# Seven-product down projection rescheduled across engines, plus reordered start-up of norms and weight splitting

A Trainium2 kernel in raw Bass, reviewed for correctness before it was run.

## The reference

~~~python
import math
import jax, jax.numpy as jnp
from jax import lax
import numpy as np
D_MODEL = 1024
BATCH = 1
SEQ = 256
DEPTH = 2
DEC_BATCH = 1
DEC_SEQ = 512
PAST_LEN = 128
GRID_W = 64
HEAD_DIM = 64
AXIAL_DIM = HEAD_DIM // 2
GQA_HEADS = 8
GQA_KV_HEADS = 2
GQA_GROUP = GQA_HEADS // GQA_KV_HEADS
DIFF_HEADS = 4
DIFF_V_DIM = 2 * HEAD_DIM
GQA_Q = GQA_HEADS * HEAD_DIM
GQA_KV = GQA_KV_HEADS * HEAD_DIM
DIFF_QK = DIFF_HEADS * 2 * HEAD_DIM
DIFF_V = DIFF_HEADS * DIFF_V_DIM
MIX_WIDTH = GQA_Q + DIFF_V
IN_WIDTH = GQA_Q + 2 * GQA_KV + 2 * DIFF_QK + DIFF_V
SPLITS = (GQA_Q, GQA_Q + GQA_KV, GQA_Q + 2 * GQA_KV, GQA_Q + 2 * GQA_KV + DIFF_QK, GQA_Q + 2 * GQA_KV + 2 * DIFF_QK)
D_FF = ((8 * D_MODEL + 3 * 256 - 1) // (3 * 256)) * 256
ROPE_THETA = 10000.0
Q_BLOCK = 128
NORM_EPS = 1e-6
DIFF_NORM_EPS = 1e-5
kernel_name = "hybrid_gqa_axial_diffattn_encoder"
def rms_norm(x, g, eps):
    xf = x.astype(jnp.float32)
    y = xf * lax.rsqrt(jnp.mean(xf * xf, axis=-1, keepdims=True) + eps)
    return (y * g.astype(jnp.float32)).astype(x.dtype)
def rope_angles(pos, dim):
    inv = ROPE_THETA ** (-jnp.arange(0, dim, 2, dtype=jnp.float32) / dim)
    ang = pos.astype(jnp.float32)[:, None] * inv[None, :]
    return jnp.cos(ang), jnp.sin(ang)
def apply_rope(x, cos, sin):
    half = x.shape[-1] // 2
    shp = (1, x.shape[1]) + (1,) * (x.ndim - 3) + (half,)
    c = cos.reshape(shp).astype(x.dtype)
    s = sin.reshape(shp).astype(x.dtype)
    x1, x2 = x[..., :half], x[..., half:]
    return jnp.concatenate([x1 * c - x2 * s, x1 * s + x2 * c], axis=-1)
def to_blocks(a):
    B, S = a.shape[:2]
    return jnp.moveaxis(a.reshape((B, S // Q_BLOCK, Q_BLOCK) + a.shape[2:]), 1, 0)
def from_blocks(o):
    o = jnp.moveaxis(o, 0, 1)
    return o.reshape((o.shape[0], o.shape[1] * o.shape[2]) + o.shape[3:])
def gqa_attention(q, k, v):
    scale = HEAD_DIM ** -0.5
    def block(qb):
        s = jnp.einsum('bqkgd,bskd->bkgqs', qb, k).astype(jnp.float32) * scale
        p = jax.nn.softmax(s, axis=-1).astype(v.dtype)
        return jnp.einsum('bkgqs,bskd->bqkgd', p, v)
    return from_blocks(lax.map(block, to_blocks(q)))
def diff_attention(q1, q2, k1, k2, v, lam):
    scale = HEAD_DIM ** -0.5
    def block(qs):
        q1b, q2b = qs
        s1 = jnp.einsum('bqhd,bshd->bhqs', q1b, k1).astype(jnp.float32) * scale
        s2 = jnp.einsum('bqhd,bshd->bhqs', q2b, k2).astype(jnp.float32) * scale
        p = (jax.nn.softmax(s1, axis=-1) - lam * jax.nn.softmax(s2, axis=-1)).astype(v.dtype)
        return jnp.einsum('bhqs,bshe->bqhe', p, v)
    return from_blocks(lax.map(block, (to_blocks(q1), to_blocks(q2))))
def encoder_layer(x, layer_idx, axial_cs, seq_cs, w_in, w_out, attn_norm, gqa_q_norm, gqa_k_norm,
                  lq1, lk1, lq2, lk2, diff_sub_norm, ffn_norm, w_gate_up, w_down):
    B, S, _ = x.shape
    (row_c, row_s, col_c, col_s) = axial_cs
    (t_c, t_s) = seq_cs
    h = rms_norm(x, attn_norm, NORM_EPS)
    proj = h @ w_in
    q_g, k_g, v_g, q_d, k_d, v_d = jnp.split(proj, SPLITS, axis=-1)
    q_g = rms_norm(q_g.reshape(B, S, GQA_HEADS, HEAD_DIM), gqa_q_norm, NORM_EPS)
    k_g = rms_norm(k_g.reshape(B, S, GQA_KV_HEADS, HEAD_DIM), gqa_k_norm, NORM_EPS)
    v_g = v_g.reshape(B, S, GQA_KV_HEADS, HEAD_DIM)
    def axial(a):
        return jnp.concatenate([apply_rope(a[..., :AXIAL_DIM], row_c, row_s),
                                apply_rope(a[..., AXIAL_DIM:], col_c, col_s)], axis=-1)
    q_g = axial(q_g).reshape(B, S, GQA_KV_HEADS, GQA_GROUP, HEAD_DIM)
    k_g = axial(k_g)
    o_g = gqa_attention(q_g, k_g, v_g).reshape(B, S, GQA_Q)
    q_d = apply_rope(q_d.reshape(B, S, DIFF_HEADS, 2, HEAD_DIM), t_c, t_s)
    k_d = apply_rope(k_d.reshape(B, S, DIFF_HEADS, 2, HEAD_DIM), t_c, t_s)
    v_d = v_d.reshape(B, S, DIFF_HEADS, DIFF_V_DIM)
    lambda_init = 0.8 - 0.6 * math.exp(-0.3 * layer_idx)
    lam = (jnp.exp(jnp.sum(lq1.astype(jnp.float32) * lk1.astype(jnp.float32)))
           - jnp.exp(jnp.sum(lq2.astype(jnp.float32) * lk2.astype(jnp.float32))) + lambda_init)
    o_d = diff_attention(q_d[..., 0, :], q_d[..., 1, :], k_d[..., 0, :], k_d[..., 1, :], v_d, lam)
    o_d = (rms_norm(o_d, diff_sub_norm, DIFF_NORM_EPS) * (1.0 - lambda_init)).reshape(B, S, DIFF_V)
    x = x + jnp.concatenate([o_g, o_d], axis=-1) @ w_out
    h = rms_norm(x, ffn_norm, NORM_EPS)
    gate, up = jnp.split(h @ w_gate_up, 2, axis=-1)
    return x + (jax.nn.silu(gate) * up) @ w_down
def encoder_trunk(x, w_in, w_out, attn_norm, gqa_q_norm, gqa_k_norm, diff_lambda_q1, diff_lambda_k1,
                  diff_lambda_q2, diff_lambda_k2, diff_sub_norm, ffn_norm, w_gate_up, w_down, final_norm):
    S = x.shape[1]
    rows = S // GRID_W
    row = jnp.repeat(jnp.arange(rows, dtype=jnp.int32), GRID_W)
    col = jnp.tile(jnp.arange(GRID_W, dtype=jnp.int32), rows)
    t = jnp.arange(S, dtype=jnp.int32)
    row_c, row_s = rope_angles(row, AXIAL_DIM)
    col_c, col_s = rope_angles(col, AXIAL_DIM)
    t_c, t_s = rope_angles(t, HEAD_DIM)
    for l in range(DEPTH):
        x = encoder_layer(x, l, (row_c, row_s, col_c, col_s), (t_c, t_s), w_in[l], w_out[l], attn_norm[l],
                          gqa_q_norm[l], gqa_k_norm[l], diff_lambda_q1[l], diff_lambda_k1[l],
                          diff_lambda_q2[l], diff_lambda_k2[l], diff_sub_norm[l], ffn_norm[l],
                          w_gate_up[l], w_down[l])
    return rms_norm(x, final_norm, NORM_EPS)
def setup_inputs(seed: int = 0) -> dict:
    key = jax.random.key(seed)
    ks = jax.random.split(key, 18)
    f32 = jnp.float32
    def gain(k, shape):
        return 1.0 + 0.02 * jax.random.normal(k, shape, f32)
    return {
        "x_prompt": jax.random.normal(ks[0], (BATCH, SEQ, D_MODEL), f32),
        "x_sample": jax.random.normal(ks[1], (DEC_BATCH, DEC_SEQ, D_MODEL), f32),
        "w_in": jax.random.normal(ks[2], (DEPTH, D_MODEL, IN_WIDTH), f32) * D_MODEL ** -0.5,
        "w_out": jax.random.normal(ks[3], (DEPTH, MIX_WIDTH, D_MODEL), f32) * MIX_WIDTH ** -0.5,
        "attn_norm": gain(ks[4], (DEPTH, D_MODEL)),
        "gqa_q_norm": gain(ks[5], (DEPTH, HEAD_DIM)),
        "gqa_k_norm": gain(ks[6], (DEPTH, HEAD_DIM)),
        "diff_lambda_q1": 0.1 * jax.random.normal(ks[7], (DEPTH, HEAD_DIM), f32),
        "diff_lambda_k1": 0.1 * jax.random.normal(ks[8], (DEPTH, HEAD_DIM), f32),
        "diff_lambda_q2": 0.1 * jax.random.normal(ks[9], (DEPTH, HEAD_DIM), f32),
        "diff_lambda_k2": 0.1 * jax.random.normal(ks[10], (DEPTH, HEAD_DIM), f32),
        "diff_sub_norm": gain(ks[11], (DEPTH, DIFF_V_DIM)),
        "ffn_norm": gain(ks[12], (DEPTH, D_MODEL)),
        "w_gate_up": jax.random.normal(ks[13], (DEPTH, D_MODEL, 2 * D_FF), f32) * D_MODEL ** -0.5,
        "w_down": jax.random.normal(ks[14], (DEPTH, D_FF, D_MODEL), f32) * D_FF ** -0.5,
        "final_norm": gain(ks[15], (D_MODEL,)),
    }
def reference(x_prompt, x_sample, w_in, w_out, attn_norm, gqa_q_norm, gqa_k_norm, diff_lambda_q1,
              diff_lambda_k1, diff_lambda_q2, diff_lambda_k2, diff_sub_norm, ffn_norm, w_gate_up, w_down,
              final_norm):
    y_prompt = encoder_trunk(x_prompt, w_in, w_out, attn_norm, gqa_q_norm, gqa_k_norm, diff_lambda_q1,
                             diff_lambda_k1, diff_lambda_q2, diff_lambda_k2, diff_sub_norm, ffn_norm,
                             w_gate_up, w_down, final_norm)
    y_sample = encoder_trunk(x_sample, w_in, w_out, attn_norm, gqa_q_norm, gqa_k_norm, diff_lambda_q1,
                             diff_lambda_k1, diff_lambda_q2, diff_lambda_k2, diff_sub_norm, ffn_norm,
                             w_gate_up, w_down, final_norm)
    return (y_prompt, y_sample)
_drawn_inputs = setup_inputs
def setup_inputs(seed=0):
    import zlib
    import numpy as np
    out = dict(_drawn_inputs(seed))
    spreads = {}
    factors = {'gqa_q_norm': 8.0,
     'gqa_k_norm': 8.0,
     'diff_lambda_q2': 4.136,
     'diff_sub_norm': 3.656,
     'ffn_norm': 3.2,
     'final_norm': 2.842}
    for name, (base, spread) in spreads.items():
        noise = np.random.default_rng([zlib.crc32(name.encode()), seed]).standard_normal(out[name].shape)
        drawn = base * np.exp(spread * noise) if base else spread * noise
        out[name] = __import__('jax').numpy.asarray(drawn.astype(out[name].dtype))
    for name, factor in factors.items():
        out[name] = (out[name] * factor).astype(out[name].dtype)
    return out
~~~

## The kernel before

This version passed the check below.

Parts that the change does not touch are left out, as marked.

~~~python
import concourse.bass as bass
from concourse import mybir
from contextlib import ExitStack
F32 = mybir.dt.float32
F32R = mybir.dt.float32r
BF16 = mybir.dt.bfloat16
F16 = mybir.dt.float16
ALU = mybir.AluOpType
ACT = mybir.ActivationFunctionType
AX = mybir.AxisListType
P = 128
D = 1024
KT = D // P
T_PROMPT, T_SAMPLE = 2, 4
T = T_PROMPT + T_SAMPLE
TOK = T * P
HALF_TOK = TOK // 2
L = 2
HD = 64
DIFF_V = 512
FF = 2816
FT = FF // P
EPS, SUB_EPS = 1e-6, 1e-5
PAIRS = 8
COLS = 512
PROJ = [(512, 256, 4, 2), (0, 512, 2, 8), (768, 512, 2, 8), (1280, 512, 2, 8), (1792, 512, 2, 0)]
G_KV, G_Q, G_DQ, G_DK, G_DV = range(5)
FIRST_BLOCK = [8, 0, 4, 10]
N_BLOCKS = [2, 4, 4, 4]
CHUNKS_IN = sum(KT // k for _, _, k, _ in PROJ)
CHUNKS_OUT = 2 * KT // 2
CHUNKS = CHUNKS_IN + CHUNKS_OUT
SPLIT_CHUNKS = CHUNKS_IN + 6
OUT_R = 4
ORDER = [0, 1, 3, 4, 2, 5]
POS = {_t: _i for _i, _t in enumerate(ORDER)}
OUT_UNITS = [(0, 0), (1, 0), (0, 1), (1, 1), (3, 0), (3, 1), (4, 0), (4, 1), (2, 0), (2, 1), (5, 1), (5, 0)]
ROW_DONE = {_t: max(_u for _u, _v in enumerate(OUT_UNITS) if _v[0] == _t) for _t in range(6)}
STEPS = PAIRS * 6
GROUPED = PAIRS // 2 * 6
RAW = 2
SPLIT = 2
assert CHUNKS % RAW == 0
GROUPS = [2, 4, 4, 4, 4, 4]
FIRST = [sum(GROUPS[:_g]) for _g in range(len(GROUPS))]
LAST_G = len(GROUPS) - 1
assert sum(GROUPS) == FT
GROUP = 4
SEVEN = [_g for _g in range(LAST_G) if GROUPS[_g] == 4]
PLAIN = [_j for _g in range(len(GROUPS)) if _g not in SEVEN for _j in range(FIRST[_g], FIRST[_g] + GROUPS[_g])]
DOWN_X, DOWN_W = [6, 7, 5], [2, 3, 4]
QUARTER = [(0, 0), (1, 1), (0, 1), (0, 1), (1, 1), (0, 0), (1, 0)]
B11, B12, B22, B21 = range(4)
T1, T2, T3, T4 = range(4)
RING = 8
RING_SLOT = [4, 5, 6, 7, 0, 1, 2, 3]
BANK_X, BANK_Y, BANK_Z = (0, 3), (1, 4), (2, 5)
DOWN_BANK = [6, 7, 2, 5, 3, 4]
LAST_BANK = [0, 1, 2, 5, 3, 4]
# ... lines 60 to 82 left out
def down_operand(g, c, k):
    n = GROUPS[g]
    first = stage_start(FT) + 3 if g == LAST_G else stage_start(FIRST[g + 1]) + 7
    return first + c * n + k
def seven_operand(g, i, k):
    return stage_start(FIRST[g + 1]) + 7 + 2 * i + k
def slots(j):
# ... lines 90 to 92 left out
OPERANDS = OUT_R + 7 * FT + sum(width(_g) for _g in range(len(GROUPS)))
# ... lines 94 to 109 left out
LOADS = [[] for _ in range(5)]
DOWN_BUFFER = {B22: 4, B11: 0, B12: 1, B21: 4}
# ... lines 112 to 121 left out
SOURCE = {}
# ... lines 123 to 131 left out
DOWN_MADE = {}
# ... lines 133 to 140 left out
    for _c in range(2):
        for _k in range(0 if _g in SEVEN else _n):
            _i = _c * _n // 2 + _k // 2
            SOURCE[down_operand(_g, _c, _k)] = (down_slot(_g, _i), ("down", _g, _i), _k % 2 * COLS, None)
assert sorted(SOURCE) == list(range(OUT_R, OPERANDS))
USED_AT = []
for _r in range(down_operand(LAST_G, 0, 0)):
    _last = any(_r == down_operand(_g, _c, _n - 1) for _g, _n in enumerate(GROUPS) if _g not in SEVEN for _c in range(2))
    _seven = any(_r == seven_operand(_g, _i, 1) for _g in SEVEN for _i in range(7))
    USED_AT.append((USED_AT[-1] if USED_AT else 0) + (T if _last else 3 if _seven else 0 if _r == OUT_R - 1 else 1))
ADDED_AT = [4 * T + sum(21 if _h in SEVEN else 2 * T for _h in range(_g)) for _g in range(len(GROUPS) + 1)]
FIRST_AT = {PRODUCT_1[_j] + (2 if group_before(_j - 1) in SEVEN else 0): _j for _j in range(2, FT)}
LAST_USED = [(0, 3), (1, 1)]
A11, A12, S1, S2, S3, A22, S4 = range(7)
BLOCKS = [(A11, 0), (A12, 0), (A11, 1), (A12, 1), (S1, 0), (A22, 0), (S2, 0), (S3, 0), (S4, 0), (A22, 1), (S1, 1),
          (S2, 1), (A11, 2), (A12, 2), (S3, 1), (S4, 1), (S1, 2), (A22, 2), (S2, 2), (S3, 2), (S4, 2)]
EVENT = {_b: _e for _e, _b in enumerate(BLOCKS)}
OUT_BANKS = 5
BLOCK_BANK = [5 + _e % 3 if _e < 15 else 6 + _e % 2 for _e in range(len(BLOCKS))]
BLOCK_BEFORE = [max([_i for _i in range(_e) if BLOCK_BANK[_i] == BLOCK_BANK[_e]], default=None) for _e in range(len(BLOCKS))]
# ... lines 161 to 165 left out
BLOCK_AT = {b: max(e for e, (bb, _) in enumerate(BLOCKS) if bb == b) for b in range(7)}
P_SCALE = 2.0 ** 14
MAP_SCALE = 2.0 ** 6
def seq_of(t):
    return (0, T_PROMPT * P, t) if t < T_PROMPT else (T_PROMPT * P, T_SAMPLE * P, t - T_PROMPT)
def build(nc, x_prompt, x_sample, w_in, w_out, gqa_q_norm, gqa_k_norm, lam_vectors, sub_gains, gains, w_gate_up,
          w_down, ident_c, rope_c, laminit_c, y_prompt, y_sample):
    ctx = ExitStack()
    with ctx:
        def sb(name, shape, dt=F32, where=ctx):
            return where.enter_context(nc.sbuf_tensor(name, shape, dt))
        class Signal:
            def __init__(self, name, per, credit=0):
                self.sem = ctx.enter_context(nc.semaphore(name))
# ... lines 180 to 296 left out
        bank = ctx.enter_context(nc.psum_tensor("bank", [P, 8, 512], F32))
        BANK_T = 6
        BANK_PT, BANK_O, BANK_M = 4, 6, 7
        BANK_FILL = 7
# ... lines 301 to 393 left out
        USED = {}
# ... lines 395 to 430 left out
        PARTS = (slice(0, T_PROMPT * P), slice(T_PROMPT * P, TOK))
# ... lines 432 to 442 left out
        def _(sp):
# ... lines 444 to 454 left out
            def load_tile(l, j):
                for u in range(2):
# ... lines 457 to 461 left out
                    elif group_before(j - 1) in SEVEN:
                        g = group_before(j - 1)
                        if u:
                            sp.wait_ge(down_t.sem, down_t.at(l, 4 * SEVEN.index(g) + T4))
                        else:
                            sp.wait_ge(ff_lo.sem, ff_lo.at(l, seven_operand(g, 4, 1)))
                    elif group_before(j - 1) is not None:
                        g = group_before(j - 1)
                        c, kk = divmod(GROUPS[g] - 2 + u, GROUPS[g] // 2)
                        sp.wait_ge(ff_lo.sem, ff_lo.at(l, down_operand(g, c, 2 * kk + 1)))
                    else:
                        sp.wait_ge(ff_lo.sem, ff_lo.at(l, operand(j - 2, 4 if s == slots(j - 2)[0] else 3)))
                    sp.dma_start(raw_of(s)[:, :].rearrange("p (k c) -> p k c", k=KT),
                                 wgu[at(l), :, :, j * P + u * FF:(j + 1) * P + u * FF].rearrange(
                                     "l p k c -> (l p) k c")).then_inc(ff_loaded[s].sem, 16)
            def load_down(l, g):
                n = GROUPS[g]
                f0 = FIRST[g]
                for i in range(n):
                    c, kk = divmod(i, n // 2)
                    s = down_slot(g, i)
                    if i < 2:
                        sp.wait_ge(ff_lo.sem, ff_lo.at(l, operand(FT - 2 if g == LAST_G else f0 + n - 1, 3 if i else 4)))
                    else:
                        sp.wait_ge(ff_lo.sem, ff_lo.at(l, down_operand(g, 0, 0) + (2 * (i - 2) + 1)))
                    sp.dma_start(raw_of(s)[:, :].rearrange("p (k c) -> p k c", k=2),
                                 wdn[at(l), :, f0 + 2 * kk:f0 + 2 * kk + 2, c * COLS:(c + 1) * COLS].rearrange(
                                     "l p k c -> (l p) k c")).then_inc(ff_loaded[s].sem, 16)
            def load_seven(l, g):
                f0 = FIRST[g]
                for b, kk, c in ((B22, 2, 1), (B11, 0, 0), (B12, 0, 1), (B21, 2, 0)):
# ... lines 493 to 495 left out
                    elif b == B22:
                        sp.wait_ge(ff_lo.sem, ff_lo.at(l, seven_operand(g - 1, 6, 1)))
                    elif b == B11:
                        sp.wait_ge(ff_lo.sem, ff_lo.at(l, operand(f0 + 3, 4)))
                    elif b == B12:
                        sp.wait_ge(ff_lo.sem, ff_lo.at(l, operand(f0 + 3, 3)))
                    else:
                        sp.wait_ge(ff_lo.sem, ff_lo.at(l, seven_operand(g, 3, 1)))
                        sp.wait_ge(down_t.sem, down_t.at(l, 4 * SEVEN.index(g) + T3))
                    sp.dma_start(raw_of(s)[:, :].rearrange("p (k c) -> p k c", k=2),
                                 wdn[at(l), :, f0 + kk:f0 + kk + 2, c * COLS:(c + 1) * COLS].rearrange(
# ... lines 507 to 526 left out
            for t in range(T):
                dst = y_prompt[0, t * P:(t + 1) * P, :] if t < T_PROMPT else \
                    y_sample[0, (t - T_PROMPT) * P:(t - T_PROMPT + 1) * P, :]
                sp.wait_ge(h_ready.sem, h_ready.at(L, t))
                sp.dma_start(dst, h_row[:, t % 3, :]).then_inc(y_stored[t % 3].sem, 16)
            for s in range(3):
                sp.wait_ge(y_stored[s].sem, 16 * T // 3)
        @block.gpsimd
        def _(pool):
            def later_loads():
                pool.dma_start(lam_in[:, :, :, :].rearrange("p i l d -> p (i l d)"),
                               row(lam_vectors.rearrange("i l d -> (i l d)"))).then_inc(lam_loaded.sem, 16)
                pool.dma_start(laminit[:, :, :], laminit_c).then_inc(laminit_loaded.sem, 16)
                for i, src in enumerate((gqa_q_norm, gqa_k_norm)):
                    pool.dma_start(qk_gain[:, i, :, :].rearrange("p l d -> p (l d)"),
                                   row(src.rearrange("l d -> (l d)"))).then_inc(const_loaded.sem, 16)
                pool.dma_start(sub_all[:, :], sub_gains).then_inc(const_loaded.sem, 16)
                pool.dma_start(rope[:, :, :, :], rope_c).then_inc(const_loaded.sem, 16)
            pool.memset(neg_half[:, :], -0.5).then_inc(pool_consts.sem, 1)
            pool.memset(eps_col[:, :], EPS).then_inc(pool_consts.sem, 1)
            def inverse_rms(l, e, sums, sums_ready, mean, mean_ready, out, out_ready, eps):
                pool.wait_ge(sums_ready.sem, sums_ready.at(l, e))
                pool.tensor_tensor(mean, sums, eps, ALU.add).then_inc(mean_ready.sem, 1)
                pool.wait_ge(mean_ready.sem, mean_ready.at(l, e))
                pool.tensor_tensor(out, mean, neg_half[:, 0:out.shape[1]], ALU.pow).then_inc(out_ready.sem, 1)
            def row_rms(l, m, t):
                e = T + POS[t] if m else t
                c = slice(t, t + 1)
                inverse_rms(l, e, ss[:, c], ss_done, ms[:, c], ms_done, rstd[:, c], rstd_done, eps_col[:, 0:1])
            def norm(l, m):
                for t in range(T):
                    row_rms(l, m, t)
                    if l == 0 and t == 2:
                        later_loads()
            def third_row(l, p):
                r1, r2 = h_rows[:, p, :], h_rows[:, p + 3, :]
                pool.wait_ge(s12_done.sem, s12_done.at(l, 2 * p + 1))
                pool.tensor_tensor(r2[:, 0:COLS], r2[:, COLS:D], r1[:, 0:COLS], ALU.subtract).then_inc(s34_done.sem, 1)
            def fourth_row(l, p):
                r1 = h_rows[:, p, :]
                pool.wait_ge(block_tr.sem, block_tr.at(l, EVENT[A12, p]))
                pool.tensor_tensor(r1[:, COLS:D], r1[:, COLS:D], r1[:, 0:COLS],
                                   ALU.subtract).then_inc(s34_done.sem, 1)
            def first_combinations(l, j):
                gs, us = slots(j)
                gate, up = raw_of(gs), raw_of(us)
                pool.wait_ge(ff_loaded[us].sem, loaded(l, us, ("up", j)))
                pool.wait_ge(ff_lo.sem, ff_lo.at(l, operand(j, 1)))
                pool.tensor_tensor(gate[:, 0:COLS], up[:, 0:COLS], gate[:, 0:COLS],
                                   ALU.subtract).then_inc(t_done.sem, 1)
                pool.wait_ge(t_done.sem, t_done.at(l, combination(j, 0)))
                pool.tensor_tensor(up[:, 0:COLS], up[:, COLS:2 * COLS], up[:, 0:COLS],
                                   ALU.subtract).then_inc(t_done.sem, 1)
            def second_combinations(l, j):
                gs, us = slots(j)
                gate, up = raw_of(gs), raw_of(us)
                pool.wait_ge(ff_lo.sem, ff_lo.at(l, operand(j, 5)))
                pool.tensor_tensor(gate[:, 0:COLS], up[:, COLS:2 * COLS], gate[:, 0:COLS],
                                   ALU.subtract).then_inc(t_done.sem, 1)
                pool.wait_ge(t_done.sem, t_done.at(l, combination(j, 2)))
                pool.wait_ge(ff_lo.sem, ff_lo.at(l, operand(j, 2)))
                pool.tensor_tensor(gate[:, COLS:2 * COLS], gate[:, COLS:2 * COLS], gate[:, 0:COLS],
                                   ALU.subtract).then_inc(t_done.sem, 1)
            def later_sum(l, g, n):
                e = SEVEN.index(g)
                if n == 0:
                    pool.wait_ge(first_sum.sem, first_sum.at(l, e))
                    out, a, b = act_quarter(1, 0), act_quarter(0, 0), act_quarter(1, 0)
                elif n == 1:
                    pool.wait_ge(part_lo_done.sem, part_lo_done.at(l, 7 * e))
                    pool.wait_ge(later_sums.sem, later_sums.at(l, 3 * e))
                    out, a, b = act_quarter(0, 0), act_sum[:, :, :], act_quarter(0, 0)
                else:
                    pool.wait_ge(part_lo_done.sem, part_lo_done.at(l, 7 * e + 1))
                    pool.wait_ge(later_sums.sem, later_sums.at(l, 3 * e + 1))
                    out, a, b = act_sum[:, :, :], act_quarter(0, 1), act_quarter(0, 0)
                pool.tensor_tensor(out, a, b, ALU.subtract).then_inc(later_sums.sem, 1)
            def split_low(l, p, part, i, b):
                cols = PARTS[part]
                hi, lo = ((q_hi, q_lo), (k_hi, k_lo))[i]
                pool.wait_ge(qk_hi_done.sem, qk_hi_done.at(l, p * 4 + (2 * part + i)))
                pool.tensor_tensor(lo[:, cols], one(qkT[:, at(b), cols]), hi[:, cols].bitcast(F32),
                                   ALU.subtract).then_inc(qk_split.sem, 1)
            def split_both(l, p, part, i, b):
                cols = PARTS[part]
                hi = (q_hi, k_hi)[i]
                pool.wait_ge(scores_done.sem, scores_done.at(l, ((p - 1) * T + (5 if part else 1)) * 2 + 1))
                pool.tensor_copy(hi[:, cols], one(qkT[:, at(b), cols])).then_inc(qk_hi_done.sem, 1)
                split_low(l, p, part, i, b)
            def chunk_low(l, n):
                pool.wait_ge(w_hi_done.sem, w_hi_done.at(l, n))
                pool.tensor_tensor(w_lo[n % SPLIT][:, :], w_raw[n % RAW][:, :], w_hi[n % SPLIT][:, :].bitcast(F32),
                                   ALU.subtract).then_inc(w_lo_done.sem, 1)
            def split_chunk(l, n):
                pool.wait_ge(w_loaded[n % RAW].sem, (l * (CHUNKS // RAW) + n // RAW + 1) * 16)
# ... lines 622 to 625 left out
                c = slice(t, t + 1)
                inverse_rms(l, (p - 4) * T + t, oss[:, c], oss_done, oms[:, c], oms_done, orstd[:, c], orstd_done,
                            eps_row[:, c])
                pool.wait_ge(orstd_done.sem, orstd_done.at(l, (p - 4) * T + t))
                pool.wait_ge(o_taken.sem, o_taken.at(l, (p - 4) * T + t))
                pool.tensor_scalar(mix[:, t, :], mix[:, t, :], orstd[:, c], None, ALU.mult).then_inc(mix_diff.sem, 1)
            pool.wait_ge(pool_consts.sem, 2)
            for l in range(L):
                norm(l, 0)
                pool.wait_ge(h_ready.sem, h_ready.at(l, T - 1))
                pool.dma_start(gain[:, :],
                               row(gains[at(l * 2 + 1), :].rearrange("o c -> (o c)"))).then_inc(gain_loaded.sem, 16)
                for g in range(2):
                    heads = PROJ[g][3]
                    for t in range(T):
                        e = g * T + t
                        b = t % 2
                        if e >= 2:
                            pool.wait_ge(scaled.sem, scaled.at(l, e - 2))
# ... lines 645 to 669 left out
                third_row(l, 1)
                row_rms(l, 1, 2)
                fourth_row(l, 1)
                first_combinations(l, 0)
                row_rms(l, 1, 5)
                first_combinations(l, 1)
                second_combinations(l, 0)
                third_row(l, 2)
                fourth_row(l, 2)
                for g in SEVEN:
                    later_sum(l, g, 0)
                    later_sum(l, g, 1)
                    later_sum(l, g, 2)
                pool.wait_ge(ff_lo.sem, ff_lo.at(l, seven_operand(SEVEN[-1], 6, 1)))
                pool.dma_start(gain[:, :],
                               row(gains[at(l * 2 + 2), :].rearrange("o c -> (o c)"))).then_inc(gain_loaded.sem, 16)
            norm(L, 0)
        @block.scalar
        def _(act):
            def high(l, n0, turn, used, event):
                act.wait_ge(w_loaded[n0 % RAW].sem, (l * (CHUNKS // RAW) + (turn + 1)) * 16)
                if used is not None:
# ... lines 692 to 704 left out
            def operand_high(l, r):
# ... lines 706 to 717 left out
                else:
                    act.wait_ge(ff_used.sem, ff_used.at(l, USED_AT[r - RING] - 1))
                act.activation(ring_of(r)[0], raw_of(s)[:, off:off + COLS], ACT.Copy).then_inc(ff_hi.sem, 1)
            act.dma_start(gain[:, :], row(gains[0, :])).then_inc(first_gain_loaded.sem, 16)
            for t in range(1, 3):
# ... lines 723 to 876 left out
            def exp(l, e, t, h):
                S = seq_of(t)[1]
# ... lines 879 to 937 left out
            for l in range(L):
# ... lines 939 to 984 left out
                for j in range(2, FT - 1):
# ... lines 986 to 992 left out
                    operand_high(l, s + 7)
                    g = group_before(j)
                    if g in SEVEN:
                        operand_high(l, s + 8)
                        part_high(l, g, 0)
                        silu_first(l, j)
                        operand_high(l, s + 9)
                        operand_high(l, s + 10)
                        silu_second(l, j - 1)
                        operand_high(l, s + 11)
                        part_high(l, g, 1)
                        for i in range(12, 15):
                            operand_high(l, s + i)
                        for i in range(1, 6):
                            operand_high(l, s + (13 + 2 * i))
                            part_high(l, g, i + 1)
                            operand_high(l, s + (14 + 2 * i))
                        operand_high(l, s + 25)
                        continue
                    silu_first(l, j)
                    operand_high(l, s + 8)
# ... lines 1014 to 1056 left out
        def _(dve):
            def low(l, n0, n):
                dve.wait_ge(w_hi_done.sem, w_hi_done.at(l, n))
                dve.tensor_tensor(w_lo[n0 % SPLIT][:, :], w_raw[n0 % RAW][:, :], w_hi[n0 % SPLIT][:, :].bitcast(F32),
                                  ALU.subtract).then_inc(w_lo_done.sem, 1)
            def normed_row(l, m, t, free, free_value):
                dve.wait_ge(rstd_done.sem, rstd_done.at(l, T + POS[t] if m else t))
                if free is not None:
                    dve.wait_ge(free.sem, free_value)
                dst = h_rows[:, t, :] if m else h_row[:, t % 3, :]
                dve.scalar_tensor_tensor(dst, x[:, t, :], rstd[:, t:t + 1], gain[:, :], ALU.mult,
                                         ALU.mult).then_inc(h_ready.sem, 1)
            def late_row(l, t):
                if l < L:
                    normed_row(l, 0, t, h_tr, h_tr.at(l, 2 * (t - 3) + 1))
                else:
                    normed_row(l, 0, t, y_stored[t % 3], 16)
            def first_combinations(l, j):
                gs, us = slots(j)
                gate, up = raw_of(gs), raw_of(us)
                dve.wait_ge(ff_loaded[us].sem, loaded(l, us, ("up", j)))
                dve.wait_ge(ff_lo.sem, ff_lo.at(l, operand(j, 1)))
                dve.tensor_tensor(gate[:, 0:COLS], up[:, 0:COLS], gate[:, 0:COLS],
                                   ALU.subtract).then_inc(t_done.sem, 1)
# ... lines 1081 to 1105 left out
            def block_low(l, e):
# ... lines 1107 to 1109 left out
                dve.tensor_tensor(lo, bank[:, BLOCK_BANK[e], :].rearrange("p (k q) -> p k q", q=P), hi.bitcast(F32),
                                  ALU.subtract).then_inc(block_lo.sem, 1)
            def early_rows(l, p):
                r1, r2 = h_rows[:, p, :], h_rows[:, p + 3, :]
# ... lines 1114 to 1116 left out
                dve.wait_ge(block_tr.sem, block_tr.at(l, EVENT[A11, p]))
                dve.tensor_tensor(r1[:, 0:COLS], s1_row(p), r1[:, 0:COLS], ALU.subtract).then_inc(s12_done.sem, 1)
            def gate_first(l, j):
                dve.wait_ge(ff_used.sem, ff_used.at(l, USED_AT[operand(j, 2)] - 1))
                dve.wait_ge(p1_kept.sem, p1_kept.at(l, j))
                dve.tensor_tensor(tile_part(j, 0), tile_part(j, 0), bank[:, BANK_Z[j % 2], 0:HALF_TOK],
                                  ALU.add).then_inc(c11_done.sem, 1)
            def up_second(l, j):
                dve.wait_ge(ff_used.sem, ff_used.at(l, USED_AT[operand(j, 5)] - 1))
                dve.wait_ge(u3_kept.sem, u3_kept.at(l, j))
                dve.tensor_tensor(tile_part(j, 3), tile_part(j, 3), bank[:, BANK_Y[j % 2], 0:HALF_TOK],
                                  ALU.add).then_inc(c22_done.sem, 1)
            def up_first(l, j):
                dve.wait_ge(ff_used.sem, ff_used.at(l, USED_AT[operand(j, 3)] - 1))
                dve.wait_ge(u2_kept.sem, u2_kept.at(l, j))
                dve.tensor_tensor(tile_part(j, 2), tile_part(j, 2), bank[:, BANK_Y[j % 2], 0:HALF_TOK],
# ... lines 1133 to 1139 left out
            def act_low(l, j):
                k = j % GROUP
                dve.wait_ge(actT_hi_done.sem, actT_hi_done.at(l, PLAIN.index(j)))
                dve.tensor_tensor(actT_lo[:, k, :], gate_pair(j), actT_hi[:, k, :].bitcast(F32),
                                  ALU.subtract).then_inc(actT_lo_done.sem, 1)
            def transposed_low(l, t):
                for b in range(2):
# ... lines 1147 to 1149 left out
                    dve.tensor_tensor(hT_lo[dst], bank[:, BANK_T + b, :].rearrange("p (k q) -> p k q", q=P),
                                      hT_hi[dst].bitcast(F32), ALU.subtract).then_inc(hT_lo_done.sem, 1)
            def add_down(l, g, c, t):
                o = down_order(c).index(t)
                dve.wait_ge(ff_used.sem, ff_used.at(l, USED_AT[down_operand(g, c, GROUPS[g] - 1)] - T + o))
                xs = x[:, t, c * COLS:(c + 1) * COLS]
                dve.tensor_tensor(xs, xs, bank[:, DOWN_BANK[t], :], ALU.add).then_inc(x_added.sem, 1)
            def down_combination(l, g, t):
                e = 4 * SEVEN.index(g)
                if t == T1:
                    dve.wait_ge(ff_loaded[1].sem, loaded(l, 1, ("down", g, B12)))
                    dve.wait_ge(ff_lo.sem, ff_lo.at(l, seven_operand(g, 0, 1)))
                    out, a, b = 0, 1, 0
                elif t == T3:
                    dve.wait_ge(down_t.sem, down_t.at(l, e + T1))
                    out, a, b = 1, 4, 1
                elif t == T2:
                    dve.wait_ge(ff_loaded[4].sem, loaded(l, 4, ("down", g, B22)))
                    dve.wait_ge(ff_lo.sem, ff_lo.at(l, seven_operand(g, 1, 1)))
                    out, a, b = 0, 4, 0
                else:
                    dve.wait_ge(ff_lo.sem, ff_lo.at(l, seven_operand(g, 5, 1)))
                    out, a, b = 4, 4, 0
                dve.tensor_tensor(raw_of(out)[:, :], raw_of(a)[:, :], raw_of(b)[:, :],
                                   ALU.subtract).then_inc(down_t.sem, 1)
            def sum_first(l, g):
                dve.wait_ge(act_ready.sem, act_ready.at(l, FIRST[g] + 3))
                dve.tensor_tensor(act_sum[:, :, :], act_quarter(1, 0), act_quarter(1, 1),
                                  ALU.add).then_inc(first_sum.sem, 1)
            def part_low(l, g, i):
                hi = part_hi[:, i % 2, :, :].bitcast(F32)
                dve.wait_ge(part_hi_done.sem, part_hi_done.at(l, 7 * SEVEN.index(g) + i))
                dve.tensor_tensor(part_lo[:, i % 2, :, :], part_source(i), hi, ALU.subtract).then_inc(part_lo_done.sem, 1)
            def add_seven(l, g, i, m):
                half, c = QUARTER[i]
                dve.wait_ge(ff_used.sem, ff_used.at(l, USED_AT[seven_operand(g, i, 1)] - 3 + m))
                if i == 3:
                    dve.wait_ge(x_added.sem, x_added.at(l, seven_added(g, 2, m)))
                xs = x[:, 3 * half + m, c * COLS:(c + 1) * COLS]
                dve.tensor_tensor(xs, xs, bank[:, (DOWN_W if i % 2 else DOWN_X)[m], :], ALU.add).then_inc(x_added.sem, 1)
            def add_last(l, u):
                dve.wait_ge(last_done.sem, last_done.at(l, u))
                c = last_halves(u // 2)[u % 2]
                xs = x[:, u // 2, c * COLS:(c + 1) * COLS]
                dve.tensor_tensor(xs, xs, bank[:, LAST_BANK[u % T], :], ALU.add).then_inc(x_added.sem, 1)
# ... lines 1195 to 1198 left out
            def value_rest(l, g, t):
# ... lines 1200 to 1202 left out
                if e >= 2:
                    dve.wait_ge(v2_done.sem, v2_done.at(l, e - 2))
                dve.tensor_tensor(rest, src, v[0][:, t, cols], ALU.subtract).then_inc(v_rest.sem, 1)
            def third_part(l, g, t):
                e = t if g == G_KV else T + t
                cols, _, rest = value_place(g, t)
                dve.wait_ge(v1_done.sem, v1_done.at(l, e))
                dve.tensor_tensor(v[2][:, t, cols], rest, v[1][:, t, cols], ALU.subtract).then_inc(v2_done.sem, 1)
            def head_sums(l, g, t):
                e = g * T + t
# ... lines 1213 to 1239 left out
            def rotate(l, g, t):
# ... lines 1241 to 1243 left out
                W = heads * HD
# ... lines 1245 to 1272 left out
            def row_max(l, e, t):
                S = seq_of(t)[1]
# ... lines 1275 to 1285 left out
            def combine(l, p, t):
                S = seq_of(t)[1]
# ... lines 1288 to 1372 left out
            def lambdas():
# ... lines 1374 to 1380 left out
                dve.wait_ge(lam_exp_done.sem, 1)
                dve.tensor_tensor(lam_dif[:, :], lam_exp[:, 1, :], lam_exp[:, 0, :], ALU.subtract).then_inc(lam_step.sem, 1)
                dve.wait_ge(lam_step.sem, 3)
                dve.tensor_tensor(lam_dif[:, :], lam_dif[:, :], laminit[:, 0, :], ALU.subtract).then_inc(lam_step.sem, 1)
                dve.wait_ge(lam_step.sem, 4)
                dve.tensor_scalar(lam_s[:, 0, :], lam_dif[:, :], -1.0, 1.0, ALU.mult, ALU.max).then_inc(lam_step.sem, 1)
                dve.wait_ge(lam_step.sem, 5)
                dve.tensor_tensor(lam_s[:, 0, :], lam_s[:, 0, :], lam_dif[:, :], ALU.max).then_inc(lam_step.sem, 1)
                dve.wait_ge(lam_step.sem, 6)
                dve.reciprocal(lam_s[:, 1, :], lam_s[:, 0, :]).then_inc(lam_step.sem, 1)
                dve.wait_ge(lam_step.sem, 7)
            dve.sem_inc(mix_gqa.sem, 2)
            dve.sem_inc(o_taken.sem, 1)
            dve.sem_inc(mixT_lo_done.sem, 1)
            dve.wait_ge(first_gain_loaded.sem, 16)
            for t in range(3):
                normed_row(0, 0, t, None, None)
            for l in range(L):
                if l == 0:
                    transposed_low(l, 0)
                    low(l, 0, 0)
                    late_row(l, 3)
                    transposed_low(l, 1)
                    late_row(l, 4)
                    low(l, 1, 1)
                    transposed_low(l, 2)
                    late_row(l, 5)
                    for t in range(3, T):
                        transposed_low(l, t)
                    lambdas()
                n = 0
                for g, (_, _, k, _) in enumerate(PROJ):
                    for c in range(KT // k):
                        if g == G_KV and c == 0:
                            low(l, 2, 2)
                            n += 1
                            continue
# ... lines 1418 to 1501 left out
                for j in range(2, FT - 1):
# ... lines 1503 to 1508 left out
                    if g in SEVEN:
                        operand_low(l, s + 7)
                        operand_low(l, s + 8)
                        down_combination(l, g, T1)
                        gate_first(l, j)
                        part_low(l, g, 0)
                        operand_low(l, s + 9)
                        operand_low(l, s + 10)
                        down_combination(l, g, T2)
                        up_first(l, j - 1)
                        gated(l, j - 1)
                        sum_first(l, g)
                        operand_low(l, s + 11)
                        part_low(l, g, 1)
                        down_combination(l, g, T3)
                        for i in range(12, 15):
                            operand_low(l, s + i)
                        for i in range(1, 6):
                            add_seven(l, g, i - 1, 0)
                            part_low(l, g, i + 1)
                            add_seven(l, g, i - 1, 1)
                            operand_low(l, s + (13 + 2 * i))
                            add_seven(l, g, i - 1, 2)
                            operand_low(l, s + (14 + 2 * i))
                            if i == 2:
                                down_combination(l, g, T4)
                        for i in (5, 6):
                            for m in range(3):
                                add_seven(l, g, i, m)
                        continue
# ... lines 1539 to 1595 left out
        def _(pe):
            def mm3(out, a_hi, a_lo, b_hi, b_lo, first, last):
                pe.matmul(out, a_hi, b_hi, start=first, stop=False)
                pe.matmul(out, a_hi, b_lo, start=False, stop=False)
# ... lines 1600 to 1752 left out
            for l in range(L):
# ... lines 1754 to 1945 left out
                def down(g):
                    n = GROUPS[g]
                    j = FIRST[g] + n - 1
                    for c in range(2):
                        for k in range(n):
                            r = down_operand(g, c, k)
                            s = (FIRST[g] + k) % GROUP
                            b_hi, b_lo = ring_of(r)
                            pe.wait_ge(ff_lo.sem, ff_lo.at(l, r))
                            if c == 0:
                                pe.wait_ge(actT_lo_done.sem, actT_lo_done.at(l, PLAIN.index(FIRST[g] + k)))
                            for t in down_order(c) if k == n - 1 else range(T):
                                if c == 0 and k == 0:
# ... lines 1959 to 1966 left out
                                rows = slice(t * P, (t + 1) * P)
                                last = mm3(bank[:, DOWN_BANK[t], :], actT_hi[:, s, rows], actT_lo[:, s, rows],
                                           b_hi, b_lo, k == 0, k == n - 1)
                                if k == n - 1 or t == T - 1:
                                    last.then_inc(ff_used.sem, 1)
                def down_seven(g):
                    j = FIRST[g] + 3
                    for i in range(7):
                        pe.wait_ge(part_lo_done.sem, part_lo_done.at(l, 7 * SEVEN.index(g) + i))
                        for k in range(2):
                            r = seven_operand(g, i, k)
                            b_hi, b_lo = ring_of(r)
                            pe.wait_ge(ff_lo.sem, ff_lo.at(l, r))
                            for m in range(3):
                                b = (DOWN_W if i % 2 else DOWN_X)[m]
                                if k == 0:
                                    if i >= 2:
                                        pe.wait_ge(x_added.sem, x_added.at(l, seven_added(g, i - 2, m)))
                                    elif b in (6, 7):
                                        pe.wait_ge(x_added.sem, x_added.at(
                                            l, down_added(0, 1, m) if g == SEVEN[0] else seven_added(g - 1, 6, m)))
                                    elif b == 5:
                                        pe.wait_ge(c11_done.sem, c11_done.at(l, j))
# ... lines 1990 to 2002 left out
                                if k == 1 or m == 2:
                                    last.then_inc(ff_used.sem, 1)
                def last_unit(u):
                    if u == 0:
# ... lines 2007 to 2018 left out
                def last_down(t):
# ... lines 2020 to 2022 left out
                    for i, (c, k) in enumerate(order):
# ... lines 2024 to 2030 left out
                        if t == 0:
                            pe.wait_ge(ff_lo.sem, ff_lo.at(l, r))
                            pe.wait_ge(actT_lo_done.sem, actT_lo_done.at(l, PLAIN.index(FIRST[LAST_G] + k)))
                        last = mm3(out[c], actT_hi[:, s, rows], actT_lo[:, s, rows], b_hi, b_lo, first, end)
                        if end:
# ... lines 2036 to 2081 left out
_INS = ["x_prompt", "x_sample", "w_in", "w_out", "gqa_q_norm", "gqa_k_norm", "lam_vectors", "sub_gains", "gains",
        "w_gate_up", "w_down"]
_OUTS = [(1, T_PROMPT * P, D), (1, T_SAMPLE * P, D)]
# ... lines 2085 to 2102 left out
def kernel(**inputs):
# ... lines 2104 to 2113 left out
    for name, a in [(n, inputs[n]) for n in _INS] + list(_shape_constants().items()):
        a = _np.ascontiguousarray(a)
        arrays[f"in_{name}_dram"] = a
        args.append(nc.dram_tensor(f"in_{name}_dram", a.shape, _mybir.dt.from_np(a.dtype), kind="ExternalInput").ap())
    for i, shape in enumerate(_OUTS):
        args.append(nc.dram_tensor(f"out_{i}_dram", shape, _mybir.dt.float32, kind="ExternalOutput").ap())
# ... lines 2120 to 2123 left out
~~~

## The change

The change moves the three later activation sums of each seven-product group from the GpSimd queue to the Vector queue, next to their consumers. It shifts the combination `T3` and the operand splits to later points in the stage. On TensorE, `down_seven` finishes both `k` halves of one output bank before starting the next, so that `add_seven` can drain banks earlier. At start-up, the low half of the second weight chunk goes to GpSimd, and constant loads and row norms are reordered so that the first transposes and matmuls begin sooner.

~~~diff
--- before.py
+++ after.py
@@ -146,9 +146,10 @@
 USED_AT = []
 for _r in range(down_operand(LAST_G, 0, 0)):
     _last = any(_r == down_operand(_g, _c, _n - 1) for _g, _n in enumerate(GROUPS) if _g not in SEVEN for _c in range(2))
     _seven = any(_r == seven_operand(_g, _i, 1) for _g in SEVEN for _i in range(7))
-    USED_AT.append((USED_AT[-1] if USED_AT else 0) + (T if _last else 3 if _seven else 0 if _r == OUT_R - 1 else 1))
+    _seven0 = any(_r == seven_operand(_g, _i, 0) for _g in SEVEN for _i in range(7))
+    USED_AT.append((USED_AT[-1] if USED_AT else 0) + (T if _last else 1 if _seven else 3 if _seven0 else 0 if _r == OUT_R - 1 else 1))
 ADDED_AT = [4 * T + sum(21 if _h in SEVEN else 2 * T for _h in range(_g)) for _g in range(len(GROUPS) + 1)]
 FIRST_AT = {PRODUCT_1[_j] + (2 if group_before(_j - 1) in SEVEN else 0): _j for _j in range(2, FT)}
 LAST_USED = [(0, 3), (1, 1)]
 A11, A12, S1, S2, S3, A22, S4 = range(7)
@@ -532,12 +533,13 @@
             for s in range(3):
                 sp.wait_ge(y_stored[s].sem, 16 * T // 3)
         @block.gpsimd
         def _(pool):
-            def later_loads():
+            def lambda_loads():
                 pool.dma_start(lam_in[:, :, :, :].rearrange("p i l d -> p (i l d)"),
                                row(lam_vectors.rearrange("i l d -> (i l d)"))).then_inc(lam_loaded.sem, 16)
                 pool.dma_start(laminit[:, :, :], laminit_c).then_inc(laminit_loaded.sem, 16)
+            def later_loads():
                 for i, src in enumerate((gqa_q_norm, gqa_k_norm)):
                     pool.dma_start(qk_gain[:, i, :, :].rearrange("p l d -> p (l d)"),
                                    row(src.rearrange("l d -> (l d)"))).then_inc(const_loaded.sem, 16)
                 pool.dma_start(sub_all[:, :], sub_gains).then_inc(const_loaded.sem, 16)
@@ -555,10 +557,12 @@
                 inverse_rms(l, e, ss[:, c], ss_done, ms[:, c], ms_done, rstd[:, c], rstd_done, eps_col[:, 0:1])
             def norm(l, m):
                 for t in range(T):
                     row_rms(l, m, t)
-                    if l == 0 and t == 2:
-                        later_loads()
+                    if l == 0 and t == 3:
+                        lambda_loads()
+                        pool.wait_ge(w_lo_done.sem, w_lo_done.at(l, 0))
+                        chunk_low(l, 1)
             def third_row(l, p):
                 r1, r2 = h_rows[:, p, :], h_rows[:, p + 3, :]
                 pool.wait_ge(s12_done.sem, s12_done.at(l, 2 * p + 1))
                 pool.tensor_tensor(r2[:, 0:COLS], r2[:, COLS:D], r1[:, 0:COLS], ALU.subtract).then_inc(s34_done.sem, 1)
@@ -586,22 +590,8 @@
                 pool.wait_ge(t_done.sem, t_done.at(l, combination(j, 2)))
                 pool.wait_ge(ff_lo.sem, ff_lo.at(l, operand(j, 2)))
                 pool.tensor_tensor(gate[:, COLS:2 * COLS], gate[:, COLS:2 * COLS], gate[:, 0:COLS],
                                    ALU.subtract).then_inc(t_done.sem, 1)
-            def later_sum(l, g, n):
-                e = SEVEN.index(g)
-                if n == 0:
-                    pool.wait_ge(first_sum.sem, first_sum.at(l, e))
-                    out, a, b = act_quarter(1, 0), act_quarter(0, 0), act_quarter(1, 0)
-                elif n == 1:
-                    pool.wait_ge(part_lo_done.sem, part_lo_done.at(l, 7 * e))
-                    pool.wait_ge(later_sums.sem, later_sums.at(l, 3 * e))
-                    out, a, b = act_quarter(0, 0), act_sum[:, :, :], act_quarter(0, 0)
-                else:
-                    pool.wait_ge(part_lo_done.sem, part_lo_done.at(l, 7 * e + 1))
-                    pool.wait_ge(later_sums.sem, later_sums.at(l, 3 * e + 1))
-                    out, a, b = act_sum[:, :, :], act_quarter(0, 1), act_quarter(0, 0)
-                pool.tensor_tensor(out, a, b, ALU.subtract).then_inc(later_sums.sem, 1)
             def split_low(l, p, part, i, b):
                 cols = PARTS[part]
                 hi, lo = ((q_hi, q_lo), (k_hi, k_lo))[i]
                 pool.wait_ge(qk_hi_done.sem, qk_hi_done.at(l, p * 4 + (2 * part + i)))
@@ -631,8 +621,10 @@
                 pool.tensor_scalar(mix[:, t, :], mix[:, t, :], orstd[:, c], None, ALU.mult).then_inc(mix_diff.sem, 1)
             pool.wait_ge(pool_consts.sem, 2)
             for l in range(L):
                 norm(l, 0)
+                if l == 0:
+                    later_loads()
                 pool.wait_ge(h_ready.sem, h_ready.at(l, T - 1))
                 pool.dma_start(gain[:, :],
                                row(gains[at(l * 2 + 1), :].rearrange("o c -> (o c)"))).then_inc(gain_loaded.sem, 16)
                 for g in range(2):
@@ -675,12 +667,8 @@
                 first_combinations(l, 1)
                 second_combinations(l, 0)
                 third_row(l, 2)
                 fourth_row(l, 2)
-                for g in SEVEN:
-                    later_sum(l, g, 0)
-                    later_sum(l, g, 1)
-                    later_sum(l, g, 2)
                 pool.wait_ge(ff_lo.sem, ff_lo.at(l, seven_operand(SEVEN[-1], 6, 1)))
                 pool.dma_start(gain[:, :],
                                row(gains[at(l * 2 + 2), :].rearrange("o c -> (o c)"))).then_inc(gain_loaded.sem, 16)
             norm(L, 0)
@@ -998,11 +986,10 @@
                         silu_first(l, j)
                         operand_high(l, s + 9)
                         operand_high(l, s + 10)
                         silu_second(l, j - 1)
-                        operand_high(l, s + 11)
                         part_high(l, g, 1)
-                        for i in range(12, 15):
+                        for i in range(11, 15):
                             operand_high(l, s + i)
                         for i in range(1, 6):
                             operand_high(l, s + (13 + 2 * i))
                             part_high(l, g, i + 1)
@@ -1175,15 +1162,29 @@
             def sum_first(l, g):
                 dve.wait_ge(act_ready.sem, act_ready.at(l, FIRST[g] + 3))
                 dve.tensor_tensor(act_sum[:, :, :], act_quarter(1, 0), act_quarter(1, 1),
                                   ALU.add).then_inc(first_sum.sem, 1)
+            def later_sum(l, g, n):
+                e = SEVEN.index(g)
+                if n == 0:
+                    dve.wait_ge(first_sum.sem, first_sum.at(l, e))
+                    out, a, b = act_quarter(1, 0), act_quarter(0, 0), act_quarter(1, 0)
+                elif n == 1:
+                    dve.wait_ge(part_lo_done.sem, part_lo_done.at(l, 7 * e))
+                    dve.wait_ge(later_sums.sem, later_sums.at(l, 3 * e))
+                    out, a, b = act_quarter(0, 0), act_sum[:, :, :], act_quarter(0, 0)
+                else:
+                    dve.wait_ge(part_lo_done.sem, part_lo_done.at(l, 7 * e + 1))
+                    dve.wait_ge(later_sums.sem, later_sums.at(l, 3 * e + 1))
+                    out, a, b = act_sum[:, :, :], act_quarter(0, 1), act_quarter(0, 0)
+                dve.tensor_tensor(out, a, b, ALU.subtract).then_inc(later_sums.sem, 1)
             def part_low(l, g, i):
                 hi = part_hi[:, i % 2, :, :].bitcast(F32)
                 dve.wait_ge(part_hi_done.sem, part_hi_done.at(l, 7 * SEVEN.index(g) + i))
                 dve.tensor_tensor(part_lo[:, i % 2, :, :], part_source(i), hi, ALU.subtract).then_inc(part_lo_done.sem, 1)
             def add_seven(l, g, i, m):
                 half, c = QUARTER[i]
-                dve.wait_ge(ff_used.sem, ff_used.at(l, USED_AT[seven_operand(g, i, 1)] - 3 + m))
+                dve.wait_ge(ff_used.sem, ff_used.at(l, USED_AT[seven_operand(g, i, 1)] - (4, 3, 1)[m]))
                 if i == 3:
                     dve.wait_ge(x_added.sem, x_added.at(l, seven_added(g, 2, m)))
                 xs = x[:, 3 * half + m, c * COLS:(c + 1) * COLS]
                 dve.tensor_tensor(xs, xs, bank[:, (DOWN_W if i % 2 else DOWN_X)[m], :], ALU.add).then_inc(x_added.sem, 1)
@@ -1392,21 +1393,19 @@
             dve.sem_inc(mix_gqa.sem, 2)
             dve.sem_inc(o_taken.sem, 1)
             dve.sem_inc(mixT_lo_done.sem, 1)
             dve.wait_ge(first_gain_loaded.sem, 16)
-            for t in range(3):
+            for t in range(2):
                 normed_row(0, 0, t, None, None)
             for l in range(L):
                 if l == 0:
                     transposed_low(l, 0)
                     low(l, 0, 0)
-                    late_row(l, 3)
-                    transposed_low(l, 1)
-                    late_row(l, 4)
-                    low(l, 1, 1)
-                    transposed_low(l, 2)
-                    late_row(l, 5)
-                    for t in range(3, T):
+                    normed_row(l, 0, 2, None, None)
+                    for t in range(1, 4):
+                        transposed_low(l, t)
+                        late_row(l, t + 2)
+                    for t in range(4, T):
                         transposed_low(l, t)
                     lambdas()
                 n = 0
                 for g, (_, _, k, _) in enumerate(PROJ):
@@ -1517,16 +1516,19 @@
                         down_combination(l, g, T2)
                         up_first(l, j - 1)
                         gated(l, j - 1)
                         sum_first(l, g)
-                        operand_low(l, s + 11)
+                        later_sum(l, g, 0)
                         part_low(l, g, 1)
-                        down_combination(l, g, T3)
-                        for i in range(12, 15):
+                        later_sum(l, g, 1)
+                        later_sum(l, g, 2)
+                        for i in range(11, 15):
                             operand_low(l, s + i)
                         for i in range(1, 6):
                             add_seven(l, g, i - 1, 0)
                             part_low(l, g, i + 1)
+                            if i == 1:
+                                down_combination(l, g, T3)
                             add_seven(l, g, i - 1, 1)
                             operand_low(l, s + (13 + 2 * i))
                             add_seven(l, g, i - 1, 2)
                             operand_low(l, s + (14 + 2 * i))
@@ -1972,13 +1974,14 @@
                 def down_seven(g):
                     j = FIRST[g] + 3
                     for i in range(7):
                         pe.wait_ge(part_lo_done.sem, part_lo_done.at(l, 7 * SEVEN.index(g) + i))
-                        for k in range(2):
-                            r = seven_operand(g, i, k)
-                            b_hi, b_lo = ring_of(r)
-                            pe.wait_ge(ff_lo.sem, ff_lo.at(l, r))
-                            for m in range(3):
+                        for m in range(3):
+                            for k in range(2):
+                                r = seven_operand(g, i, k)
+                                b_hi, b_lo = ring_of(r)
+                                if m == 0:
+                                    pe.wait_ge(ff_lo.sem, ff_lo.at(l, r))
                                 b = (DOWN_W if i % 2 else DOWN_X)[m]
                                 if k == 0:
                                     if i >= 2:
                                         pe.wait_ge(x_added.sem, x_added.at(l, seven_added(g, i - 2, m)))
~~~

## The check

The check is the build for the chip, then a run in the instruction-level simulator with its race detector on. The run must end, and the outputs must be finite and agree with the reference within bounds. The ways it can end:

A. it passes
B. a data race: two accesses to the same memory (SBUF, PSUM or DRAM) that nothing orders, a PSUM bank conflict among them
C. a semaphore race: a wait that different increments can meet, or an increment or clear that is not ordered with a wait and can change what the wait sees
D. deadlock or hang: instructions wait on each other for ever, whether the build finds the cycle, the simulator stops, or the run times out
E. NaN or inf turns up in an output or on the way
F. wrong values: finite, but they differ from the reference by more than the check allows
G. a read of memory that was never written or still holds another tile's data, or an access out of bounds
H. the build refuses the kernel: no space, an operand or instruction that the hardware rules do not allow, or a check of the builder such as low-precision accumulation
I. the chip stops the program with an error

## The review, before the run

**`ff_used` counts: safe.** With `m` outermost, `if k == 1 or m == 2` fires at (0,1), (1,1), (2,0) and (2,1), four times per product. Operand k=0 is finished at the third increment and k=1 at the fourth. This matches `1 if _seven else 3 if _seven0`. Events U-4, U-3 and U-1 complete m=0, 1 and 2, which is `(4, 3, 1)[m]`. The total per product is unchanged.

**PSUM in `down_seven`: safe.** Each `m` has its own bank. The waits under `k == 0` still precede the first write to that bank. Waiting for both operands at `m == 0` only brings the second wait forward.

**`later_sum` on the Vector queue: safe.** S3 follows `first_sum`. S2 overwrites A11 after `part_lo_done` 7e. S4 overwrites `act_sum` after 7e+1. Both `part_low` calls stand earlier in the same queue, and all three `later_sums` increments stay on one engine in order.

**Start-up: appears safe.** GpSimd waits for `w_lo_done.at(l, 0)` before `chunk_low(l, 1)`, so increments 0 and 1 are ordered. Increment 2 comes from `low(l, 2, 2)`. That follows `late_row` 4, which needs `rstd_done` from a GpSimd instruction issued after the chunk. Rows 3, 4 and 5 still wait on `h_tr`, and `h_ready` still counts 0 to 5. The lambda loads are still issued. The gain loads come later but still count on `const_loaded`.

**Least trusted: the new place of `down_combination(l, g, T3)`.** First, which product uses T3:

- `seven_operand(g, i, k)` is s+7+2i+k, so product 4 is s+15 and s+16.
- `T3` writes `raw_of(1)` as B22 - B12.
- `QUARTER`, the alternating banks and the buffer waits fit the Winograd order: A11·B11, S1·T1, S2·T2, S4·B22, S3·T3, A12·B21, A22·T4.
- `load_tile` supports this: one slot is released by `seven_operand(g, 4, 1)`, the last split of buffer 1, and the other by `T4`.
- B21 is reloaded into buffer 4 after product 3, and `T4` waits for product 5, so products 5 and 6 use B21 and T4.

So `operand_high(l, s + 15)` on ScalarE reads T3 and must wait for `down_t` event T3. The body of `operand_high` and the filling of `DOWN_MADE` are not shown. Without that wait the earlier version would have had a race, because the ring wait for s+7 says nothing about T3.

ScalarE, unchanged, at i=1:

- `operand_high(l, s + (13 + 2 * i))`, which is s+15 and waits for T3;
- `part_high(l, g, i + 1)`, which is part 2;
- `operand_high` of s+16.

VectorE, new, at i=1:

- `add_seven(l, g, 0, 0)`;
- `part_low(l, g, 2)`, which waits for `part_hi_done` of part 2;
- only then `if i == 1: down_combination(l, g, T3)`.

VectorE cannot reach T3 until ScalarE has done `part_high` 2. ScalarE cannot reach `part_high` 2 until T3 exists. The Trainium skill's PSUM page says both queues are strict FIFO, so neither engine can step past its wait.

No other engine breaks the cycle. Only VectorE increments `down_t`, and only ScalarE's `part_high` produces `part_hi_done`. TensorE stops at product 2 for `part_lo_done`. The sync queue holds B21, which also waits for T3.

In the version before, T3 stood before `operand_low` of s+12, ahead of `part_low(l, g, 2)`, so there was no cycle.

The first seven-product group of layer 0 (g=1, j=6) already meets this. The start-up code runs before it, so a race there would be reported first, but none was found. Shapes and dtypes are the same as before, so a build refusal is unlikely.

Chances: A 5%, B 3%, C 4%, D 85%, E 0.5%, F 1%, G 0.5%, H 0.5%, I 0.5%.

Forecast: D

## The result

The version deadlocked.

~~~text
DeadlockException: Deadlock detected!
simulate(): machine quiescent with 17 timeline(s) still parked — deadlock:
  core 0 I-14270: parked on SemWait { wait: SyncWait { sync_type: semaphore, id: 185, ant_name: Some("part_lo_done"), wait_mode: sem_ge_imm, wait_value: Some(3), wait_reg: None }, receive_overhead_ns: 12 }
  core 0 I-147: parked on SemWait { wait: SyncWait { sync_type: semaphore, id: 181, ant_name: Some("down_t"), wait_mode: sem_ge_imm, wait_value: Some(3), wait_reg: None }, receive_overhead_ns: 0 }
  core 0 I-2440: parked on SemWait { wait: SyncWait { sync_type: semaphore, id: 181, ant_name: Some("down_t"), wait_mode: sem_ge_imm, wait_value: Some(3), wait_reg: None }, receive_overhead_ns: 4 }
  core 0 I-6639: parked on SemWait { wait: SyncWait { sync_type: semaphore, id: 184, ant_name: Some("part_hi_done"), wait_mode: sem_ge_imm, wait_value: Some(3), wait_reg: None }, receive_overhead_ns: 7 }
  core 0 I-6641: parked on DeviceAcquire { device: Engine { engine: DVE, component: WAIT_STAGE }, role: OTHER, parts: DeviceParts { mask: 65535, mode: 0 } }
  core 0 I-6643: parked on DeviceAcquire { device: Engine { engine: DVE, component: WAIT_STAGE }, role: OTHER, parts: DeviceParts { mask: 65535, mode: 0 } }
  core 0 I-6645: parked on DeviceAcquire { device: Engine { engine: DVE, component: WAIT_STAGE }, role: OTHER, parts: DeviceParts { mask: 65535, mode: 0 } }
  core 0 I-6647: parked on DeviceAcquire { device: Engine { engine: DVE, component: WAIT_STAGE }, role: OTHER, parts: DeviceParts { mask: 65535, mode: 0 } }
  core 0 I-6649: parked on DeviceAcquire { device: Engine { engine: DVE, component: WAIT_STAGE }, role: OTHER, parts: DeviceParts { mask: 65535, mode: 0 } }
  core 0 I-6651: parked on DeviceAcquire { device: Engine { engine: DVE, component: WAIT_STAGE }, role: OTHER, parts: DeviceParts { mask: 65535, mode: 0 } }
  core 0 I-6653: parked on DeviceAcquire { device: Engine { engine: DVE, component: WAIT_STAGE }, role: OTHER, parts: DeviceParts { mask: 65535, mode: 0 } }
  core 0 I-6655: parked on DeviceAcquire { device: Engine { engine: DVE, component: WAIT_STAGE }, role: OTHER, parts: DeviceParts { mask: 65535, mode: 0 } }
  core 0 I-6663: parked on DeviceAcquire { device: Engine { engine: DVE, component: ISSUE_QUEUE }, role: OTHER, parts: DeviceParts { mask: 65535, mode: 0 } }
  core 0 I-874: parked on SemWait { wait: SyncWait { sync_type: semaphore, id: 188, ant_name: Some("ff_lo"), wait_mode: sem_ge_imm, wait_value: Some(194), wait_reg: None }, receive_overhead_ns: 8 }
~~~

## The repair

A later version passed the same check. Against the failing version:

~~~diff
--- before.py
+++ after.py
@@ -985,20 +985,20 @@
                         part_high(l, g, 0)
                         silu_first(l, j)
                         operand_high(l, s + 9)
                         operand_high(l, s + 10)
                         silu_second(l, j - 1)
                         part_high(l, g, 1)
                         for i in range(11, 15):
                             operand_high(l, s + i)
                         for i in range(1, 6):
+                            part_high(l, g, i + 1)
                             operand_high(l, s + (13 + 2 * i))
-                            part_high(l, g, i + 1)
                             operand_high(l, s + (14 + 2 * i))
                         operand_high(l, s + 25)
                         continue
                     silu_first(l, j)
                     operand_high(l, s + 8)
                     operand_high(l, s + 9)
                     silu_second(l, j - 1)
                     operand_high(l, s + 10)
                     operand_high(l, s + 11)
~~~

## Why

The fault is the new place of `T3` on VectorE combined with an unchanged order on ScalarE. Both engines work through their queues in order.

**VectorE, group stage, trip i=1 of `for i in range(1, 6):`**
1. `add_seven(l, g, i - 1, 0)`
2. `part_low(l, g, i + 1)`, which is part 2 and waits on `part_hi_done`
3. `if i == 1:` then `down_combination(l, g, T3)`, the only producer of the third `down_t` increment in this group

**ScalarE, same trip**
1. `operand_high(l, s + (13 + 2 * i))`, which is s+15
2. `part_high(l, g, i + 1)`, which is part 2 and gives the third `part_hi_done`

From s+7+2i+k, s+15 is `seven_operand(g, 4, 0)`, the first operand of product 4. It reads the result of T3. ScalarE therefore waits for work that stands behind VectorE's wait for part 2, and VectorE waits for work that stands behind ScalarE's wait for T3. Neither can go on.

The numbers fit layer 0 and the first seven-product group. Event index `T3` is 2, so its wait value is 3. `part_low` with i=2 waits at index 7·0+2, also value 3.

The tool prints exactly five semaphore waits, and they can be matched one to each instruction queue:
- `part_hi_done` 3 is VectorE at `part_low` 2. Its following instructions are parked on the engine's `WAIT_STAGE` and `ISSUE_QUEUE`.
- `part_lo_done` 3 is TensorE in `down_seven` at product 2.
- `down_t` 3 appears twice. One is the sync queue at the B21 load: its earlier wait, on s+14 through `ff_lo`, was met by `operand_low` calls that precede `part_low` 2. The other is ScalarE by elimination.
- `ff_lo` 194 fits GpSimd's gain load after the last group. With 14 operands per seven-product group, `seven_operand(SEVEN[-1], 6, 1)` counts to index 193.

TensorE, the sync queue and GpSimd are downstream. The cycle itself has two members, ScalarE and VectorE.

In the version before the change, T3 came before `part_low(l, g, 2)`. ScalarE could then get past s+15 before doing part 2, even though the two engines ran the pair in opposite orders.

**The repair.** It moves `part_high(l, g, i + 1)` ahead of `operand_high(l, s + (13 + 2 * i))`. At i=1 ScalarE produces part 2 first. VectorE finishes `part_low` 2 and issues T3, and only then is T3 needed for s+15. This removes the cycle itself; no wait was weakened. On every trip the two engines now take part, then operand, then operand.

The repair has no other lines. The new `ff_used` arithmetic, the `m`-outer loop, the moved `later_sum` and the start-up changes all stay in the version that passed, so none of them fails this check.

**Not settled.** The wait inside `operand_high` is in lines left out, so its exact form is inferred from the tool's second `down_t` wait and the elimination above. Which of I-147 and I-2440 is ScalarE is not shown. The tool counts 17 parked timelines and prints 14. Putting T3 back before `part_low(l, g, 2)` on VectorE should also break the cycle; not run.

## On a chip

A chip would hang too: the Trainium skill's PSUM page says the ScalarE and VectorE queues are strict FIFO, so neither engine could step past its wait. The skill's page on debugging hangs lists an unsatisfiable set of semaphore waits among the causes of a kernel-level hang; no chip run is shown.

## The review in hindsight

The review was right. The deciding step was to write out both engines' order for trip i=1 and compare the positions of the waits: "VectorE cannot reach T3 until ScalarE has done `part_high` 2. ScalarE cannot reach `part_high` 2 until T3 exists."

It could take that step without the body of `operand_high`. It identified product 4 as the user of T3 from the operand arithmetic and the buffer releases, then argued that the earlier version would have raced if no wait existed. The second `down_t` 3 wait in the tool text bears this out.

It also put the sync queue's B21 load among the waiters outside the cycle and named the first seven-product group of layer 0. Wait values of 3 on both semaphores agree. Its finding that the `ff_used` counts, the PSUM order, `later_sum` and the start-up were safe agrees with the repaired version, which keeps all of them and passes. No real flaw stands out.

## What to carry to other kernels

When a producer moves later in one engine's queue, list every wait that now stands ahead of it. For each, check that the engine supplying it is not itself stopped, earlier in its own queue, by a wait that depends on the moved producer, directly or through another queue.
Two engines that perform the same pair of steps in opposite orders can be safe only because some result was made early. Moving that result between the steps can turn the difference into a deadlock; here, giving both engines one order cured it.
In a deadlock report, match the semaphore waits to engines one by one, then separate the queues in the cycle from those that merely wait on it.
